# A change to a kernel

A Trainium2 kernel in Tile. Each change is traced through the code before it is run; then its result is given, and at the end why.

## The inputs

From the reference program:

~~~python
D_MODEL = 1024
BATCH = 1
SEQ = 128
DEPTH = 2
DEC_BATCH = 1
DEC_SEQ = 256
PAST_LEN = 128
GRID_W = 64
N_BRANCH = 4
BRANCH_W = 256
RET_HEADS = 4
RET_DK = 64
RET_DV = 64
S5_GROUPS = 16
S5_GROUP_CH = 16
S5_STATE = 64
GLA_HEADS = 4
GLA_DK = 32
GLA_DV = 64
GLA_RANK = 16
GLA_TAU = 16.0
NA_HEADS = 4
NA_DH = 64
NA_WIN_H = 8
NA_WIN_W = 16
D_FF = 4 * D_MODEL
CHUNK = 64
QBLOCK = 128
ROPE_BASE = 10000.0
EPS = 1e-6
IN_SIZES = (RET_HEADS * RET_DK, RET_HEADS * RET_DK, RET_HEADS * RET_DV, RET_HEADS * RET_DV,
            S5_GROUPS * S5_GROUP_CH,
            GLA_HEADS * GLA_DK, GLA_HEADS * GLA_DK, GLA_HEADS * GLA_DV, GLA_HEADS * GLA_DV, 2 * GLA_RANK,
            NA_HEADS * NA_DH, NA_HEADS * NA_DH, NA_HEADS * NA_DH)
D_IN = sum(IN_SIZES)
kernel_name = 'hybrid_diffusion_gated_branch_step'
_first_inputs = setup_inputs
_narrow_inputs = setup_inputs
~~~

The reference program's inputs, by name, type and shape:

~~~text
x_prompt: float32 [1, 128, 1024]
x_sample: float32 [1, 256, 1024]
c: float32 [1, 1024]
cache_na_k: float32 [1, 2, 128, 4, 64]
cache_na_v: float32 [1, 2, 128, 4, 64]
state_ret: float32 [1, 2, 2, 4, 64, 64]
state_s5: float32 [1, 2, 2, 16, 64, 2]
state_gla: float32 [1, 2, 2, 4, 32, 64]
c_ctx: float32 [1024]
w_ada: float32 [2, 1024, 6144]
b_ada: float32 [2, 6144]
g_norm: float32 [2, 4, 1024]
w_in: float32 [2, 1024, 2848]
ret_log_decay: float32 [2, 2, 4]
ret_gn: float32 [2, 256]
s5_lambda_re: float32 [2, 2, 16, 64]
s5_lambda_im: float32 [2, 2, 16, 64]
s5_log_dt: float32 [2, 2, 16]
s5_b_re: float32 [2, 2, 16, 64, 16]
s5_b_im: float32 [2, 2, 16, 64, 16]
s5_c_re: float32 [2, 2, 16, 16, 64]
s5_c_im: float32 [2, 2, 16, 16, 64]
s5_d: float32 [2, 256]
s5_w_glu: float32 [2, 256, 512]
s5_b_glu: float32 [2, 512]
gla_w_gate: float32 [2, 2, 16, 128]
gla_b_gate: float32 [2, 2, 128]
gla_gn: float32 [2, 256]
na_rpb: float32 [2, 4, 15, 31]
w_branch: float32 [2, 4, 256, 1024]
w_merge: float32 [2, 1024, 4096]
b_merge: float32 [2, 4096]
w_out: float32 [2, 1024, 1024]
w_mlp1: float32 [2, 1024, 4096]
w_mlp2: float32 [2, 4096, 1024]
~~~

## The kernel

This version passes the check below. Parts that the changes do not touch are left out, as marked.

~~~python
import math
from contextlib import ExitStack, contextmanager, nullcontext
from itertools import chain
import numpy as np
import concourse.bacc as bacc
import concourse.bass as bass
from concourse import bass_utils, mybir
from concourse.tile import TileContext
F32 = mybir.dt.float32
F32R = mybir.dt.float32r
I32 = mybir.dt.int32
U8 = mybir.dt.uint8
AF = mybir.ActivationFunctionType
ALU = mybir.AluOpType
ADD, SUB, MUL = ALU.add, ALU.subtract, ALU.mult
D = 1024
NCTX = 128
NLAT = 256
T = NCTX + NLAT
DEPTH = 2
KT = D // 128
EPS = 1e-6
G = 16
NB = T // 8
GRID_W = 64
_OFF = np.cumsum([0, 256, 256, 256, 256, 256, 128, 128, 256, 256, 32, 256, 256, 256])
O_RQ, O_RK, O_RV, O_RG, O_SU, O_GQ, O_GK, O_GV, O_GG, O_GLR, O_NQ, O_NK, O_NV = [int(o) for o in _OFF[:13]]
WARM = (1, 0, 0, 0, 8)
CUT1, CUT2 = 9, 9
PR_BG, PR_SET, PR_NORM = 150, 60, 400
RES_POOL = (2, 3, 4, 5, 6)
OUT_ORDER = ((0,), (2,), (1, 3), (5,), (4, 6), (7,))
OUT_POOL = (2, 5)
NORM_ORDER = "h r01 c0 c1 r2 f0 c2 f1 f2 r3 r4 l c3 r5 r6 r7 c4 f3 c5 f4 c7 f5 c6 f7 f6".split()
NW = 3
NPRE = 3
NRAW = 3
RAW4 = 4
LAG0, LAG1 = 2, 44
NA_RATE = 2
READ_LAG = 1
FOUR = ([((0, 1, 2), (k,)) for k in range(3)] + [((3,), range(3))] + [(range(4), (k,)) for k in range(3, 6)]
        + [((b,), (6, 7)) for b in range(4)])
C_GN, C_BADA, C_BMRG, C_BGLU, C_RGN, C_GGN, C_GB, C_RLC, C_RLB = 0, 32, 80, 112, 116, 118, 120, 122, 126
NCOL = 134
class Kernel:
    def __init__(self, ctx, tc, d):
        self.tc, self.nc, self.d = tc, tc.nc, d
        ent = ctx.enter_context
        self.sb = ent(tc.tile_pool(name="sb", bufs=1))
        self.ps = ent(tc.tile_pool(name="ps", bufs=1, space=bass.MemoryType.PSUM))
        self.n = 0
# ... lines 53 to 55 left out
        self.after = {}
# ... lines 57 to 64 left out
    def tile(self, tag, shape, dt=F32, bufs=1):
        self.n += 1
        return self.sb.tile(list(shape), dt, tag=tag, name=f"{tag}_{self.n}", bufs=bufs)
    def c1(self, shape=(128, T), dt=F32):
        return self.tile("c1", shape, dt, 4)
    def c3(self, shape, dt=F32):
        return self.tile("c3", shape, dt, 3)
    def g1(self, shape=(128, T), dt=F32):
        return self.tile("g1", shape, dt, 2)
    def g3(self, shape, dt=F32):
        return self.tile("g3", shape, dt, 3)
    def r3(self, shape, dt=F32):
        return self.tile("r3", shape, dt, 2)
    def mid(self, shape, dt=F32):
        return self.tile("mid", shape, dt, 3)
    def sm(self, shape, dt=F32):
        return self.tile("sm", shape, dt, 7)
    def few(self, n, dt=F32):
        return self.tile("few", [128, n], dt, 9)
    def row(self, tag, dt=F32, shape=(128, 8, T)):
        return self.tile(tag, shape, dt, 1)
    def psum(self, tag, shape, bufs):
        self.n += 1
        return self.ps.tile(list(shape), F32, tag=tag, name=f"{tag}_{self.n}", bufs=bufs)
    def mmps(self, n=T, p=128):
        return self.psum("mm", [p, n], 3)
    def xps(self, n=512, p=128):
        return self.psum("mx", [p, n], 3)
    def yps(self, n=512, p=128):
        return self.psum("my", [p, n], 2)
    def split(self, hi, lo, src):
        self.nc.scalar.copy(hi, src)
        self.nc.vector.tensor_tensor(lo, src, hi.bitcast(F32), op=SUB)
    def prefetch(self, n):
        nc = self.nc
        while len(self.loaded) < n and (self.stream or self.raws):
            self.load_raw()
            self.high()
            self.low()
    def high(self):
# ... lines 105 to 109 left out
        else:
            wh = self.tile("wh", [128, 1024], F32R, NW)
            wl = self.tile("wl", [128, 1024], F32R, NW)
# ... lines 113 to 116 left out
    def spare_w(self):
        return [self.r3([128, 1024], F32R) for _ in range(2)]
    def low(self):
        wh, wl, raw = self.half
        cols = raw.shape[-1]
        self.nc.vector.tensor_tensor(wl[:, :cols], raw, wh[:, :cols].bitcast(F32), op=SUB)
        self.loaded.append((wh, wl))
        self.load_raw()
    def load_raw(self):
        while self.stream and len(self.raws) < self.nraw:
            ap = self.stream.pop(0)
            raw = self.tile("wf", [128, 1024], bufs=NRAW)[:, :ap.shape[-1]]
            self.nc.sync.dma_start(raw, ap)
            self.raws.append(raw)
    def next_w(self, jobs=True):
        self.prefetch(NPRE)
        if jobs:
            self.step()
        return self.loaded.pop(0)
    def start(self, job, rate=1, later=0):
        self.jobs.append([job, rate, later])
        return job
    def piece(self, j):
        with self.background(j[2]) if j[2] else nullcontext():
            more = next(j[0], self) is not self
        if not more:
            self.jobs.remove(j)
        return more
    def step(self):
        for j in list(self.jobs):
            for _ in range(j[1]):
                if not self.piece(j):
                    break
    def finish(self, *jobs):
        while any(not jobs or j[0] in jobs for j in self.jobs):
            for j in list(self.jobs):
                if not jobs or j[0] in jobs:
                    self.piece(j)
    def mm3(self, out, lh, ll, rh, rl, start, stop):
        mm = self.nc.tensor.matmul
        mm(out, lh, rh, start=start, stop=False)
        mm(out, lh, rl, start=False, stop=False)
        mm(out, ll, rh, start=False, stop=stop)
    def gemm_a(self, out, xs, start=True, stop=True, m=128):
        wh, wl = self.next_w()
        for k, (xh, xl) in enumerate(xs):
            self.mm3(out, wh[:, k * m:(k + 1) * m], wl[:, k * m:(k + 1) * m], xh, xl,
                     start and k == 0, stop and k == len(xs) - 1)
    def gemm_first(self, xs, ordered=True):
        ps = [self.spare[0] if self.spare else self.mmps(), self.mmps(), self.mmps(), self.xps()[:, 0:T]]
# ... lines 167 to 191 left out
    def load(self, tag, name, shape, dt=F32, eng=None):
        t = self.tile(tag, shape, dt)
        (eng or self.nc.gpsimd).dma_start(t, self.d[name])
        return t
    def constants(self):
        nc = self.nc
        self.ident = self.load("ident", "c_ident", [128, 128], eng=nc.sync)
        self.ones = self.tile("ones", [128, 1])
        nc.vector.memset(self.ones, 1.0)
        self.negh = self.tile("negh", [128, 12])
        nc.vector.memset(self.negh, -0.5)
    def constants_late(self):
        nc = self.nc
        self.cent = self.load("cent", "c_cent", [128, 128], eng=nc.sync)
        self.perm = self.load("perm", "c_perm", [128, 128], eng=nc.sync)
        self.bones = self.load("bones", "c_bones", [128, 2], eng=nc.sync)
        gm = self.mid([128, 5, 32])
        nc.sync.dma_start(gm, self.d["c_gmask"])
        self.gmask = self.tile("gmask", [128, 5, 32], U8)
        nc.scalar.copy(self.gmask, gm)
    def exp_acc(self, out, x, n):
# ... lines 213 to 221 left out
        cs = [1.0 / math.factorial(i) for i in range(9)]
        v.tensor_scalar(p, r, cs[8], cs[7], op0=MUL, op1=ADD)
# ... lines 224 to 227 left out
        v.tensor_tensor(out, p, ki.bitcast(F32), op=MUL)
    def cmul(self, eng, ore, oim, are, aim, bre, bim, shape, tmp, conj=False):
        p, q = tmp(shape), tmp(shape)
        eng.tensor_tensor(ore, are, bre, op=MUL)
        eng.tensor_tensor(p, aim, bim, op=MUL)
        eng.tensor_tensor(oim, are, bim, op=MUL)
        eng.tensor_tensor(q, aim, bre, op=MUL)
        eng.tensor_tensor(ore, ore, p, op=ADD if conj else SUB)
        eng.tensor_tensor(oim, oim, q, op=SUB if conj else ADD)
    def s5_setup(self):
# ... lines 238 to 268 left out
        for _ in range(2):
# ... lines 270 to 290 left out
        coef = self.tile("s5coef", [128, 2, n])
# ... lines 292 to 299 left out
        mu = self.tile("s5mu", [128, 2, 2, n])
# ... lines 301 to 304 left out
        pw = self.tile("s5pw", [128, 2, n, 9])
        pv = self.tile("s5pv", [128, 2, n, 8])
# ... lines 307 to 316 left out
    def s5_part(self, l, c):
        a, dr = divmod(c, 2)
        o = dr * 8 + 2 * a
        return slice(o, o + 2), slice(l * 16 + o, l * 16 + o + 2)
# ... lines 321 to 332 left out
        for par in range(2):
# ... lines 334 to 360 left out
    def s5_readout(self, l, bc, bbd):
        nc, d = self.nc, self.d
        dg = self.tile("dg", [128, 2, 16])
# ... lines 364 to 399 left out
    def silu_c(self):
        nc = self.nc
        self.cb = [self.tile("fa", [128, D]), self.tile("fb", [128, 1536])[:, 0:D]]
        for g in range(2):
            cb, th = self.cb[g], self.mid([128, D])
            nc.sync.dma_start(cb, self.d["c2"][g:g + 1, :].to_broadcast([128, D]))
            nc.scalar.activation(th, cb, AF.Tanh, scale=0.5)
            nc.vector.scalar_tensor_tensor(cb, th, 1.0, cb, op0=ADD, op1=MUL)
    def layer_cols(self, l):
        cols = self.tile("cols", [128, NCOL], bufs=2)
        self.nc.sync.dma_start(cols, self.d["cols"][l])
        mod = self.tile("mod", [128, 48, 2], bufs=2)
        return cols, mod
    def ada_col(self, w, mod, n, turn):
        nc = self.nc
        for g in range(2):
            o = mod[:, n, g:g + 1]
            j = self.mid([128, D])
            if (turn + g) % 3 < 2:
                nc.vector.scalar_tensor_tensor(j, w, 0.5, self.cb[g], op0=MUL, op1=MUL, accum_out=o)
            else:
                nc.gpsimd.tensor_tensor(j, w, self.cb[g], op=MUL)
                nc.scalar.activation(j, j, AF.Copy, scale=0.5, accum_out=o)
    def ada(self, l, cm, first, count):
        nc = self.nc
        cols, mod = cm
        for n in range(first, first + count):
            w = self.r3([128, D])
            nc.sync.dma_start(w, self.d["w_ada"][l, n])
            self.ada_col(w, mod, n, 2 * n)
            yield
        fs = slice(first, first + count)
        b = cols[:, C_BADA + first:C_BADA + first + count].unsqueeze(2).to_broadcast([128, count, 2])
        nc.vector.tensor_tensor(mod[:, fs], mod[:, fs], b, op=ADD)
    def ada_load(self, t):
        ws = []
        for n in (2 * t, 2 * t + 1):
            if n < 12 and n % 3 == 0:
                self.w_rows = self.row("r" + "ABCD"[n // 3], shape=(128, 3, 4, 2, 128))
            w = self.w_rows[:, n % 3] if n < 12 else (self.r3 if n < 14 else self.mid)([128, 4, 2, 128])
            self.nc.sync.dma_start(w, self.d["w_ada0"][t, n % 2])
            ws.append(w)
        return ws
    def ada_first(self, rb):
        nc = self.nc
        self.cols, self.mod = cols, mod = self.cm[0]
        fb = self.tile("fb", [128, 1536])
        cs, sel = fb[:, 0:256].rearrange("p (k m) -> p k m", k=8), fb[:, 256:260]
# ... lines 448 to 455 left out
        for _ in range(3):
# ... lines 457 to 475 left out
        scale = self.tile("ma0", [128, 8, 2], bufs=2)
# ... lines 477 to 480 left out
        for t in range(KT):
            with self.first():
# ... lines 483 to 487 left out
                res = self.tile("fa", [128, D])[:, t * 128:(t + 1) * 128]
# ... lines 489 to 498 left out
    def mod_scale(self, tag, part, gn, plus1, half):
        v = self.nc.vector
        o = self.tile(tag, [128, 8, 2], bufs=2)
        gb = self.cols[:, C_GN + 8 * gn:C_GN + 8 * gn + 8].unsqueeze(2).to_broadcast([128, 8, 2])
        with self.first():
            v.scalar_tensor_tensor(o, self.mod[:, 8 * part:8 * part + 8], 1.0 if plus1 else 0.0, gb, op0=ADD, op1=MUL)
            if half:
                v.tensor_scalar(o, o, 0.5, None, op0=MUL)
        return o
    def colsum(self, ps, sq, first, last):
        for i in range(3):
            self.nc.tensor.matmul(ps[:, i * 128:(i + 1) * 128], sq[:, i * 128:(i + 1) * 128],
                                  self.ones.to_broadcast([128, 128]), start=first and i == 0, stop=last and i == 2)
    def sums(self, ps):
        return ps[:, 0:T].rearrange("p (i n) -> p i n", n=128)[:, :, 0]
    def rstd(self, src):
        r = self.few(3)
        self.nc.gpsimd.tensor_tensor(r, src, self.negh[:, 0:3], op=ALU.pow)
        return r
    def spread(self, r, out=None):
        out = self.xps() if out is None else out
        for i in range(3):
            self.nc.tensor.matmul(out[:, i * 128:(i + 1) * 128], r[:, i:i + 1].to_broadcast([128, 128]), self.ident,
                                  start=True, stop=True)
        return out[:, 0:T]
    def first(self):
        return self.tc.high_priority(PR_NORM)
    def no_sync(self, i, before):
        info = mybir.DependencyInfo(mybir.DependencyClass.NoSync, mybir.DependencyReason.DATA)
        self.tc.add_manual_dep(i, before, info, reason="order")
    def traced(self):
        return self.nc.cur_bb.bb.instructions
    @contextmanager
    def in_order(self):
        traced = self.traced()
        n = len(traced)
        yield
        nc = self.nc
        last = {e.engine: None for e in (nc.tensor, nc.vector, nc.scalar, nc.gpsimd)}
        for j, i in enumerate(traced[n:], n):
            if i.engine in last and (i.engine != nc.tensor.engine or j >= self.dry):
                if last[i.engine]:
                    self.no_sync(i, last[i.engine])
                last[i.engine] = i.name
        self.after = last
    @contextmanager
    def background(self, later):
        traced = self.traced()
        n = len(traced)
        self.tc.cur_priority += later
        yield
        self.tc.cur_priority -= later
        for i in traced[n:]:
            if self.after.get(i.engine):
                self.no_sync(i, self.after[i.engine])
    def hold(self):
        e = (self.nc.vector.engine, self.nc.scalar.engine, self.nc.gpsimd.engine)
        self.after = {i.engine: i.name for i in self.traced() if i.engine in e}
# ... lines 557 to 561 left out
        for c, cs in ((0, slice(0, NCTX)), (1, slice(NCTX, T))):
# ... lines 563 to 570 left out
    def run_dry(self, x):
        self.dry = len(self.traced())
        self.spare = (self.mmps(), x) if x is not None else None
    def warm(self, n):
        if self.spare:
            ps, x = self.spare
            for _ in range(n):
                self.nc.tensor.matmul(ps, self.loaded[0][0][:, 0:128], x, start=True, stop=True)
    def norm_first(self, x, tmp):
        nc = self.nc
        ps = self.xps()
# ... lines 582 to 587 left out
        self.ms = self.tile("ms", [128, 3], bufs=2)
# ... lines 589 to 592 left out
    def add_residual(self, ks, e):
        for k in ks:
            e.tensor_tensor(self.m[:, k], self.m[:, k], self.rb1[e is self.nc.vector], op=MUL)
        for k in ks:
            e.tensor_tensor(self.x[:, k], self.x[:, k], self.m[:, k], op=ADD)
    def residual(self, a, more):
# ... lines 599 to 619 left out
        rb = self.spread(r1)
# ... lines 621 to 625 left out
        q, b, v2, ms = self.few(3), self.few(3), self.few(3), self.tile("ms", [128, 3], bufs=2)
# ... lines 627 to 629 left out
        v.tensor_tensor(ms, self.sums(t2), b, op=MUL)
# ... lines 631 to 633 left out
        rb = self.spread(self.rstd(v2))
        self.warm(WARM[4])
        return rb
    def apply_norm(self, rb, scale, shift, order, fast=0, late=()):
        nc = self.nc
        V, P, A = nc.vector, nc.gpsimd, nc.scalar
# ... lines 640 to 642 left out
        def c(k):
            for g, cs in groups:
                V.scalar_tensor_tensor(u[:, k, cs], x[:, k, cs], scale[:, k, g:g + 1], rb[:, cs], op0=MUL, op1=MUL)
            for g, cs in groups:
                if g and k == fast:
                    V.tensor_scalar(hh[:, k, cs], u[:, k, cs], shift[:, k, g:g + 1], None, op0=ADD)
                else:
                    A.activation(hh[:, k, cs], u[:, k, cs], AF.Identity, bias=shift[:, k, g:g + 1])
        def f(k):
            for g, cs in groups:
                V.scalar_tensor_tensor(hl[:, k, cs], u[:, k, cs], shift[:, k, g:g + 1], hh[:, k, cs].bitcast(F32),
                                       op0=ADD, op1=SUB)
        def h():
            self.extra += late
            self.high()
        def r(*ks):
            self.add_residual(ks, P if ks[0] in RES_POOL else V)
# ... lines 660 to 662 left out
    def gate_silu(self, o, hs):
        nc = self.nc
        for i in range(2):
            ps = self.mmps()
            self.gemm_a(ps, hs)
            th = self.c1()
            nc.scalar.activation(th, ps, AF.Tanh, scale=0.5)
            nc.vector.scalar_tensor_tensor(o[:, i], th, 1.0, ps, op0=ADD, op1=MUL)
    def gemm_v(self, o, hs):
        nc = self.nc
        ps = [self.mmps(256) for _ in range(3)]
# ... lines 674 to 684 left out
    def put_branches(self):
        self.brh, self.brl = self.row("rE", F32R), self.row("rX", F32R)
        for br in (1, 3, 0, 2):
            for i in range(2):
                self.split(self.brh[:, 2 * br + i], self.brl[:, 2 * br + i], self.out[br][:, i])
    def head_norm(self, o, gate, gn):
        nc = self.nc
        vps = self.xps()
        for i in range(2):
            ps = self.xps()
            nc.tensor.matmul(ps[:, 0:T], self.cent, o[:, i], start=True, stop=True)
            sq = self.c1()
            nc.scalar.activation(sq, ps[:, 0:T], AF.Square)
            nc.vector.tensor_copy(o[:, i], ps[:, 0:T])
            for j in range(3):
                nc.tensor.matmul(vps[:, i * 6 + 2 * j:i * 6 + 2 * j + 2], sq[:, j * 128:(j + 1) * 128], self.bones,
                                 start=True, stop=True)
        r = self.few(12)
        nc.vector.tensor_scalar(r, vps[:, 0:12], EPS, None, op0=ADD)
        nc.gpsimd.tensor_tensor(r, r, self.negh, op=ALU.pow)
        for i in range(2):
            ps = self.xps()
            for j in range(3):
                for par in range(2):
                    c = i * 6 + 2 * j + par
                    nc.tensor.matmul(ps[64 * par:64 * par + 64, j * 128:(j + 1) * 128], r[:, c:c + 1].to_broadcast([128, 64]),
                                     self.ident, start=True, stop=True)
            nc.vector.tensor_tensor(o[:, i], o[:, i], ps[:, 0:T], op=MUL)
            nc.vector.scalar_tensor_tensor(o[:, i], o[:, i], gn[:, i:i + 1], gate[:, i], op0=MUL, op1=MUL)
    def s5_in(self, l, first):
# ... lines 715 to 723 left out
        self.u8 = self.tile("u8", [128, G, NB])
# ... lines 725 to 731 left out
        vs, xs = vx[:, 0], vx[:, 1]
# ... lines 733 to 753 left out
        vs, xs = self.s5_vx[:, 0], self.s5_vx[:, 1]
        xbd = self.row("rB", shape=(128, 2, 2, 16, NB))
        for par in range(2):
# ... lines 757 to 780 left out
        for par in range(2):
# ... lines 782 to 839 left out
    def gla_in(self, l, hs):
# ... lines 841 to 857 left out
        ps = self.mmps()
        self.gemm_a(ps, hs)
        nc.scalar.mul(self.gq, ps, 32 ** -0.5)
        ps = self.mmps()
        self.gemm_a(ps, hs)
        nc.scalar.copy(self.gk, ps)
        ps = self.mmps(T, 32)
        self.gemm_a(ps, hs, m=32)
# ... lines 866 to 875 left out
        nc.scalar.activation(az, az, AF.Exp, scale=-1.0)
        nc.scalar.activation(az, az, AF.Ln, bias=1.0)
        rs = self.g3([128, 774])
        nc.gpsimd.memset(rs, 1.0)
        nc.gpsimd.memset(rs.rearrange("p (a n) -> p a n", n=129)[:, :, 0:1], 0.0)
        for dr in range(2):
            nc.vector.tensor_tensor(la[:, dr, :, 1:129], la[:, dr, :, 1:129],
                                    az[:, dr].rearrange("p (a b) -> p a b", b=128), op=SUB)
        nc.vector.tensor_tensor_scan(cum, rs, la.rearrange("p a b c -> p (a b c)"), 0.0, MUL, ADD)
    def gla_mix(self, l):
        nc = self.nc
        V, P, A = nc.vector, nc.gpsimd, nc.scalar
        cum, v = self.gcum, self.gv
        q, k = self.gq, self.gk
        qbd = self.qbd
        own = self.ra[:, 0:1536].rearrange("p (i h n) -> p i h n", i=3, h=4)
        far = self.ra[:, 1536:2560].rearrange("p (i h n) -> p i h n", i=2, h=4)
        near = self.gnear
        heads = [slice(32 * h, 32 * h + 32) for h in range(4)]
        def grams(ps, kx, i, w, flip):
            for b in range(128 // w):
                o = i * 128 + w * (b ^ flip)
                nc.tensor.matmul(ps[w * b:w * b + w], kx[:, i * 128 + w * b:i * 128 + w * b + w], qbd[:, :, o:o + w],
                                 start=True, stop=True, tile_position=(0, w * b))
        def decays(lv):
            s = 1 << lv
            nb = 64 // s
            sh = [128, 3, nb, s]
# ... lines 904 to 912 left out
            V.tensor_tensor(e5[:, 1, :, :, 0], em, eb[:, :, :, 0], op=SUB)
            A.activation(ex, ex, AF.Exp, scale=1.0 / 16.0)
            return ex
        for h in range(4):
            A.copy(qbd[heads[h], h], q[heads[h]])
        ex = decays(0)
        ps = self.xps()
        for i in range(3):
            grams(ps[:, i * 128:(i + 1) * 128], k, i, 32, 0)
        A.mul(near, ps[:, 0:T].rearrange("p (a n) -> p a n", n=32), 2.0)
        yield
        for lv in range(7):
            nxt = decays(lv + 1) if lv < 6 else None
            kx = self.g1()
            V.tensor_tensor(kx, k, ex[:, 0], op=MUL)
            for h in range(4):
                V.tensor_tensor(qbd[heads[h], h], q[heads[h]], ex[heads[h], 1], op=MUL)
            ex = nxt
            if lv < 6:
                ps = self.xps()
                for i in range(3):
                    grams(ps[:, i * 128:(i + 1) * 128], kx, i, 32, lv // 5)
                pv = ps[:, 0:T].rearrange("p (a n) -> p a n", n=32)
                if lv < 5:
                    V.copy_predicated(near, self.gmask[:, lv].unsqueeze(1).to_broadcast([128, 12, 32]), pv)
                else:
                    for b in range(4):
                        r, c = slice(32 * b, 32 * b + 32), slice(32 * (b ^ 1), 32 * (b ^ 1) + 32)
                        A.copy(own[r, :, :, c], pv[r].rearrange("p (i h) n -> p i h n", h=4))
            else:
                for i in range(3):
                    ps = self.xps(256)
                    grams(ps, kx, i, 64, 1)
                    for b in range(2):
                        r, c = slice(64 * b, 64 * b + 64), slice(64 - 64 * b, 128 - 64 * b)
                        A.copy(own[r, i, :, c], ps[r].rearrange("p (h n) -> p h n", h=4))
            yield
        for b in range(4):
            r = slice(32 * b, 32 * b + 32)
            A.copy(own[r, :, :, r], near[r].rearrange("p (i h) n -> p i h n", h=4))
        sh = [128, 3, 128]
        fi, eb = cum[:, 0, :, 1:129], cum[:, 1, :, 0:128]
# ... lines 955 to 958 left out
        V.tensor_tensor(qf[:, 1].rearrange("p (i s) -> p i s", i=3), ee, eb, op=SUB)
        A.activation(kf[:, 0], kf[:, 0], AF.Exp, scale=1.0 / 16.0)
        A.activation(kf[:, 1].rearrange("p (i s) -> p i s", i=3), eb, AF.Exp, scale=1.0 / 16.0)
        A.activation(qf[:, 0].rearrange("p (i s) -> p i s", i=3), fi, AF.Exp, scale=1.0 / 16.0)
        A.activation(qf[:, 1], qf[:, 1], AF.Exp, scale=1.0 / 16.0)
        V.tensor_tensor(kf, kf, k.unsqueeze(1).to_broadcast([128, 2, T]), op=MUL)
        V.tensor_tensor(qf, qf, q.unsqueeze(1).to_broadcast([128, 2, T]), op=MUL)
        tot = self.tile("tot", [128, 2])
        A.activation(tot[:, 0:1], cum[:, 0, 1, 128:129], AF.Exp, scale=1.0 / 16.0)
        A.activation(tot[:, 1:2], cum[:, 1, 2, 128:129], AF.Exp, scale=1.0 / 16.0)
        s0 = self.g3([128, 2, 256])
        P.dma_start(s0, self.d["st_gla"][l])
        for kt, qt, dr in ((1, 2, 0), (2, 1, 1)):
            cs = slice(qt * 128, (qt + 1) * 128)
            for h in range(4):
                A.copy(qbd[heads[h], h, cs], qf[heads[h], dr, cs])
            ps = self.xps()
            nc.tensor.matmul(ps, kf[:, dr, kt * 128:(kt + 1) * 128], qbd[:, :, cs], start=True, stop=True)
            A.copy(far[:, kt - 1], ps.rearrange("p (h n) -> p h n", n=128))
        yield
        for dr in range(2):
            ps = self.xps()
            nc.tensor.transpose(ps[:, 0:128], kf[:, dr, 0:128], self.ident)
            kt = self.g1([128, 128])
            A.copy(kt, ps[:, 0:128])
            ps = self.xps()
            nc.tensor.matmul(ps[:, 0:256], kt, v[:, 0], start=True, stop=True)
            so = self.g1([128, 256])
            A.copy(so, ps[:, 0:256])
            P.dma_start(self.d["o_gla"][l, dr], so)
        V.tensor_scalar(qf[:, 0, 256:384], qf[:, 0, 256:384], tot[:, 0:1], None, op0=MUL)
        V.tensor_scalar(qf[:, 1, 128:256], qf[:, 1, 128:256], tot[:, 1:2], None, op0=MUL)
        o = self.g3([128, 2, T])
        tl = [slice(i * 128, (i + 1) * 128) for i in range(3)]
        for pr in range(2):
            ps = self.xps()
            for dr in range(2):
                nc.tensor.matmul(ps[:, 128:384], s0[:, dr, pr * 128:(pr + 1) * 128], qf[:, dr, 128:384],
                                 start=dr == 0, stop=False)
            for par in range(2):
                h = 2 * pr + par
                r = slice(64 * par, 64 * par + 64)
                hv = v[:, :, h * 64:(h + 1) * 64]
                for i in range(3):
                    nc.tensor.matmul(ps[r, tl[i]], hv[:, i], own[:, i, h], start=False, stop=False)
                for i in (1, 2):
                    nc.tensor.matmul(ps[r, tl[3 - i]], hv[:, i], far[:, i - 1, h], start=False, stop=i == 2)
            A.copy(o[:, pr], ps[:, 0:T])
        yield
        self.head_norm(o, self.gg, self.ggn_h)
        yield
        self.out[2] = o
    def ret_in(self, hs):
        nc = self.nc
        ft = self.row("rD", shape=(128, 3072))
        f = [ft[:, i * 768:(i + 1) * 768] for i in range(4)]
        rope = self.r3([128, 2, NLAT])
        nc.sync.dma_start(rope, self.d["c_rope"])
        self.rq, self.rk = (a.rearrange("p (a n) -> p a n", a=2) for a in f[0:2])
        self.rv = f[2].rearrange("p (a n) -> p a n", a=3)
        self.rg = f[3].rearrange("p (a n) -> p a n", a=2)
        for dst, sc in ((self.rq, 1.0), (self.rk, 0.125)):
            for pr in range(2):
                ps = self.mmps()
                self.gemm_a(ps, hs)
                raw = dst[:, pr]
                nc.scalar.mul(raw, ps, sc)
                pp = self.xps()
                nc.tensor.matmul(pp[:, 0:NLAT], self.perm, raw[:, NCTX:T], start=True, stop=True)
                m, c = self.c1([128, NLAT]), self.c1([128, NLAT])
                nc.vector.tensor_tensor(m, pp[:, 0:NLAT], rope[:, 1], op=MUL)
                nc.vector.tensor_tensor(c, raw[:, NCTX:T], rope[:, 0], op=MUL)
                nc.vector.tensor_tensor(raw[:, NCTX:T], c, m, op=ADD)
        self.gemm_v(self.rv, hs)
        self.gate_silu(self.rg, hs)
    def ret_mix(self, l):
        nc = self.nc
        V, A = nc.vector, nc.scalar
        v, q, k = self.rv, self.rq, self.rk
        rs = self.tile("rs", [128, 768])
        s0 = rs[:, 0:512].rearrange("p (a d n) -> p a d n", a=2, d=2)
        sout = rs[:, 512:768].rearrange("p (a d n) -> p a d n", a=2, d=2)
        nc.gpsimd.dma_start(s0, self.d["st_ret"][l])
        u = self.ra[:, 2560:2817]
        nc.gpsimd.dma_start(u, self.d["c_up"])
        for pr in range(2):
            lg = [self.cols[:, C_RLC + 2 * dr + pr:C_RLC + 2 * dr + pr + 1] for dr in range(2)]
            tb = self.r3([128, 768])
            qt = tb[:, 0:512].rearrange("p (d n) -> p d n", d=2)
            kt = tb[:, 512:768].rearrange("p (d n) -> p d n", d=2)
            A.activation(qt[:, 0], u[:, 1:257], AF.Exp, scale=lg[0])
            A.activation(qt[:, 1], u[:, 256:0:-1], AF.Exp, scale=lg[1])
            A.activation(kt[:, 0], u[:, 127::-1], AF.Exp, scale=lg[0])
            A.activation(kt[:, 1], u[:, 0:128], AF.Exp, scale=lg[1])
            V.tensor_tensor(qt, qt, q[:, pr, NCTX:T].unsqueeze(1).to_broadcast([128, 2, NLAT]), op=MUL)
            V.tensor_tensor(kt, kt, k[:, pr, 0:NCTX].unsqueeze(1).to_broadcast([128, 2, NCTX]), op=MUL)
            for dr in range(2):
                ps = self.xps(128)
                nc.tensor.transpose(ps, kt[:, dr], self.ident)
                kx = self.c1([128, 128])
                A.copy(kx, ps)
                ps = self.xps(128)
                nc.tensor.matmul(ps, kx, v[:, 0, pr * 128:(pr + 1) * 128], start=True, stop=True)
                for par in range(2):
                    r = slice(64 * par, 64 * par + 64)
                    A.copy(sout[r, pr, dr], ps[r, 64 * par:64 * par + 64])
            yield
            po = self.yps()
            for dr in range(2):
                nc.tensor.matmul(po[:, 128:384], s0[:, pr, dr], qt[:, dr], start=dr == 0, stop=False)
            for par in range(2):
                h = 2 * pr + par
                r = slice(64 * par, 64 * par + 64)
                b = [self.cols[:, C_RLB + 4 * dr + h:C_RLB + 4 * dr + h + 1] for dr in range(2)]
                rd, rn = self.c1(), self.c1()
                V.tensor_scalar(rd, self.delta, 0.0, b[0], op0=ALU.max, op1=MUL)
                V.tensor_scalar(rn, self.delta, 0.0, b[1], op0=ALU.min, op1=MUL)
                V.tensor_tensor(rd, rd, rn, op=SUB)
                A.activation(rd, rd, AF.Exp)
                V.tensor_tensor(rd[:, 128:256], rd[:, 128:256], self.ident, op=ADD)
                pc = self.xps(128)
                nc.tensor.matmul(pc, k[r, pr, 0:NCTX], q[r, pr, 0:NCTX], start=True, stop=True)
                ps = self.xps()
                for n, i in enumerate((2, 1)):
                    nc.tensor.matmul(ps[:, n * 256:(n + 1) * 256], k[r, pr, i * 128:(i + 1) * 128], q[r, pr, NCTX:T],
                                     start=True, stop=True)
                sl = self.r3([128, 640])
                V.tensor_tensor(sl[:, 512:640], pc, rd[:, 128:256], op=MUL)
                for n in range(2):
                    V.tensor_tensor(sl[:, n * 256:(n + 1) * 256], ps[:, n * 256:(n + 1) * 256],
                                    rd[:, n * 128:n * 128 + 256], op=MUL)
                hv = v[:, :, h * 64:(h + 1) * 64]
                nc.tensor.matmul(po[r, 0:128], hv[:, 0], sl[:, 512:640], start=False, stop=False)
                nc.tensor.matmul(po[r, 128:384], hv[:, 2], sl[:, 0:256], start=False, stop=False)
                nc.tensor.matmul(po[r, 128:384], hv[:, 1], sl[:, 256:512], start=False, stop=True)
            A.copy(q[:, pr], po[:, 0:T])
            yield
        nc.gpsimd.dma_start(self.d["o_ret"][l], sout)
        self.head_norm(q, self.rg, self.rgn_h)
        yield
        self.out[0] = q
    def na_in(self, l, hs, first):
        nc = self.nc
        self.ft = self.row("rE", shape=(128, 3072))
        self.nk = self.tile("fa", [128, 2, 512])
        fb = self.tile("fb", [128, 1536])
        self.nq = fb[:, 0:768].rearrange("p (a n) -> p a n", a=2)
        self.nv = fb[:, 768:1536].rearrange("p (a n) -> p a n", a=3)
        nc.gpsimd.dma_start(self.nk[:, :, T:512], self.d["na_k"][l])
        for i in range(2):
            ps = first[i] if i < len(first) else self.mmps()
            if i >= len(first):
                self.gemm_a(ps, hs)
            with self.first():
                nc.scalar.mul(self.nq[:, i], ps, 0.125)
            if i < len(first) and l == 0:
                self.behind = self.traced()[-1].name
        for pr in range(2):
            ps = self.mmps()
            self.gemm_a(ps, hs)
            with self.first():
                nc.scalar.copy(self.nk[:, pr, 0:T], ps)
        self.gemm_v(self.nv, hs)
        nc.gpsimd.dma_start(self.d["o_nk"][l], self.nk[:, :, 0:NCTX])
        nc.gpsimd.dma_start(self.d["o_nv"][l], self.nv[:, 0])
    def na_mix(self, l):
        nc = self.nc
        V, A = nc.vector, nc.scalar
        q, k, v = self.nq, self.nk, self.nv
        cv = self.ft[:, 2694:2950]
        nc.gpsimd.dma_start(cv, self.d["na_v"][l])
        rb = self.row("rB", shape=(128, 3072))
        unit = 0
        for pr in range(2):
            for i in range(3):
                for par in range(2):
                    h = 2 * pr + par
                    r = slice(64 * par, 64 * par + 64)
                    n = 384 if i else 128
                    o = 1024 * (unit % 3)
                    unit += 1
                    s, pT, bias = rb[:, o:o + n], rb[:, o + 384:o + 384 + n], rb[:, o + 768:o + 1024]
                    ps = self.yps()
                    nc.tensor.matmul(ps[:, 0:n], q[r, pr, 128 * i:128 * (i + 1)], k[r, pr, 128:512] if i else k[r, pr, 0:128],
                                     start=True, stop=True)
                    if i:
                        nc.sync.dma_start(bias, self.d["na_bias"][l, pr, :, par, i - 1])
                        V.tensor_tensor(s[:, 0:256], ps[:, 0:256], bias, op=ADD)
                        A.copy(s[:, 256:384], ps[:, 256:384])
                    else:
                        A.copy(s, ps[:, 0:n])
                    mx, sm, rs = self.few(1), self.few(1), self.few(1)
                    V.tensor_reduce(mx, s, axis=mybir.AxisListType.X, op=ALU.max, negate=True)
                    A.activation(s, s, AF.Exp, bias=mx, accum_out=sm)
                    V.reciprocal(rs, sm)
                    V.tensor_scalar(s, s, rs, None, op0=MUL)
                    yield
                    pt = self.yps()
                    for j in range(n // 128):
                        nc.tensor.transpose(pt[:, j * 128:(j + 1) * 128], s[:, j * 128:(j + 1) * 128], self.ident)
                    A.copy(pT, pt[:, 0:n])
                    vs = [v[:, 1], v[:, 2], cv] if i else [v[:, 0]]
                    for j, lv in enumerate(vs):
                        nc.tensor.matmul(pt[r, 384:512], lv[:, h * 64:(h + 1) * 64], pT[:, j * 128:(j + 1) * 128],
                                         start=j == 0, stop=j == len(vs) - 1)
                    A.copy(q[r, pr, 128 * i:128 * (i + 1)], pt[r, 384:512])
                    yield
        self.out[3] = q
    def gates(self, tag, j, hs):
        nc = self.nc
        gt = self.row(tag)
        for e in range(2):
            for n in range(4):
                ps = self.mmps()
                self.gemm_a(ps, hs)
                c = n * 8 + 2 * j + e
                nc.scalar.activation(gt[:, e * 4 + n], ps, AF.Tanh, scale=0.5, bias=self.bmrg_h[:, c:c + 1])
        return gt
    def up(self, dt, gt, mgh, mgl):
        nc = self.nc
        wh, wl = self.next_w(jobs=False)
        us = []
        for n in range(4):
            ps = self.mmps()
            for k in range(2):
                ws = slice((2 * n + k) * 128, (2 * n + k + 1) * 128)
                self.mm3(ps, wh[:, ws], wl[:, ws], self.brh[:, 2 * n + k], self.brl[:, 2 * n + k], k == 0, k == 1)
            u = self.c1()
            with self.first():
                nc.vector.scalar_tensor_tensor(u, gt[:, (dt % 2) * 4 + n], 1.0, ps, op0=ADD, op1=MUL)
            us.append(u)
        nc.gpsimd.tensor_tensor(us[0], us[0], us[1], op=ADD)
        nc.gpsimd.tensor_tensor(us[2], us[2], us[3], op=ADD)
        nc.vector.tensor_tensor(us[0], us[0], us[2], op=ADD)
        self.split(mgh[:, dt], mgl[:, dt], us[0])
    def mixers(self, l, hs, hook, first):
        first = self.s5_in(l, first or self.gemm_first(hs))
        hook("s5")
        self.na_in(l, hs, first)
        na = self.start(self.na_mix(l), NA_RATE)
        self.gla_in(l, hs)
        self.gemm_v(self.gv, hs)
# ... lines 1201 to 1230 left out
    def out_proj(self, l, mg):
        nc, d = self.nc, self.d
        self.x = self.row("rX")
        for k in range(KT):
            nc.sync.dma_start(self.x[:, k], d["x"][k] if l == 0 else d["x_mid"][k])
        g1 = self.mod_scale("mg1", 2, 1, False, True)
        self.m = self.row("rE")
        a = self.row("rB")
        with ExitStack() as chain:
            for k in range(KT):
                ps = self.mmps()
                if k == KT - 3:
                    self.finish()
                    self.extra.append(self.spare_w())
                self.gemm_a(ps, mg)
                if k >= KT - 3:
# ... lines 1247 to 1254 left out
            with self.first():
                rb = self.residual(a, True)
                self.hh, self.hl = self.row("hh", F32R), self.row("hl", F32R)
                return self.apply_norm(rb, *norm, NORM_ORDER, late=[self.spare_w()])
    def mlp_up(self, half, hs):
        nc = self.nc
# ... lines 1261 to 1274 left out
    def mlp_down(self, half, hh, norm):
        nc = self.nc
        f = self.m
        if half == 1:
            g2 = self.mod_scale("mg2", 5, 3, False, False)
            a = self.row("hl")
        with ExitStack() as chain:
# ... lines 1282 to 1321 left out
    def norm(self, l, part):
        self.cols, self.mod = self.cm[l]
        return (self.mod_scale(f"ma{part}", part + 1, 2 * part // 3, True, False), self.mod[:, 8 * part:8 * part + 8])
# ... lines 1325 to 1344 left out
    def _half(self, tag, c, n):
        o = self.tile(tag, [128, n], bufs=2)
        self.nc.vector.tensor_scalar(o, self.cols[:, c:c + n], 0.5, None, op0=MUL)
        return o
    def weights(self, l):
        d = self.d
        out = list(d["w_in"][l, i] for i in range(22))
        out = out[0:2] + out[8:14] + out[2:4] + [d["w_glr"][l]] + out[4:8] + out[14:]
        mrg = [d["w_merge"][l, i] for i in range(32)]
        br = [d["w_branch"][l, i] for i in range(8)]
        out += mrg[0:16] + br[0:2] + mrg[16:24] + br[2:4] + mrg[24:32] + br[4:8]
        out += [d["w_out"][l, i] for i in range(8)]
        for half in range(2):
            out += [d["w_mlp1"][l, half * 16 + i] for i in range(16)]
            out += [d["w_mlp2"][l, half, k, s] for k in range(8) for s in range(2)]
        return out
# ... lines 1361 to 1404 left out
def body(tc, d):
    with ExitStack() as ctx:
        dram = ctx.enter_context(tc.tile_pool(name="dram", bufs=1, space=bass.MemoryType.DRAM))
        for k, s in SCRATCH.items():
            d[k] = dram.tile(list(s), F32, tag=k, name=k)
        Kernel(ctx, tc, d).run()
def _blocks(w):
    k, n = w.shape
    return np.ascontiguousarray(w.reshape(k // 128, 128, n // 128, 128).transpose(2, 1, 0, 3)).reshape(n // 128, 128, k)
# ... lines 1414 to 1438 left out
    for lv in range(5):
# ... lines 1440 to 1443 left out
def _bias_index():
    t = np.arange(NLAT)
    r, c = t // GRID_W, t % GRID_W
    cs = np.clip(c - 8, 0, GRID_W - 16)
    ok = (c[None] >= cs[:, None]) & (c[None] < cs[:, None] + 16)
    ri = r[None] - r[:, None] + 7
    ci = np.clip(c[None] - c[:, None] + 15, 0, 30)
    return np.where(ok, ri * 31 + ci, 15 * 31)
def layout(i):
# ... lines 1453 to 1459 left out
    L = DEPTH
    def colz(v):
        return v.reshape(-1, 128).T
# ... lines 1463 to 1477 left out
    def tok(w):
        return w.reshape(2, 4, 128, 256).transpose(0, 2, 1, 3).reshape(2, 128, 1024)
    def wi(l, o, n):
        return i["w_in"][l][:, o:o + n]
# ... lines 1482 to 1503 left out
    def st(v):
        return v.reshape(L, 2, 8, 2, 64).transpose(3, 4, 0, 1, 2).reshape(128, L * 16)
# ... lines 1506 to 1522 left out
    for par in range(2):
# ... lines 1524 to 1536 left out
OUTS = {
# ... lines 1538 to 1540 left out
SCRATCH = {
# ... lines 1542 to 1544 left out
def unlayout(r):
    y = r["o_x"].reshape(D, T).T
    nk = r["o_nk"].transpose(0, 3, 2, 1).reshape(DEPTH, NCTX, 4, 64)
    nv = r["o_nv"].reshape(DEPTH, NCTX, 4, 64)
    ret = r["o_ret"].reshape(DEPTH, 2, 64, 2, 2, 64).transpose(0, 4, 3, 1, 2, 5).reshape(DEPTH, 2, 4, 64, 64)
    s5 = r["o_s5"].reshape(DEPTH, 2, 64, 2, 2, 8).transpose(0, 4, 5, 1, 2, 3).reshape(DEPTH, 2, 16, 64, 2)
    gl = r["o_gla"].reshape(DEPTH, 2, 4, 32, 4, 64)
    gl = np.stack([gl[:, :, h, :, h] for h in range(4)], 2)
    c = np.ascontiguousarray
    return (c(y[None, :NCTX]), c(y[None, NCTX:]), c(nk[None]), c(nv[None]), c(ret[None]), c(s5[None]), c(gl[None]))
def kernel(**inputs):
# ... lines 1556 to 1558 left out
    for k, v in a.items():
        d[k] = nc.dram_tensor(k, list(v.shape), mybir.dt.from_np(v.dtype), kind="ExternalInput").ap()
    for k, s in OUTS.items():
        d[k] = nc.dram_tensor(k, list(s), F32, kind="ExternalOutput").ap()
# ... lines 1563 to 1569 left out
~~~

## The check

Each version is built for the chip and then run in the instruction-level simulator with its race detector on. The run must end, and the outputs must be finite and agree with the reference within bounds. A version can fail by a data race, a semaphore race, a deadlock, NaN or inf, wrong values, a read of memory that it has not written, or a refusal by the build. The simulator fills memory that was never written with NaN and refuses most reads of bytes that still belong to an earlier tile. Tile gives a tile its slot at its first write; tiles of one tag take their slots in the order in which the code first writes them, while other ready work may be reordered; a deadlock over slots is found when the kernel is built.

## Change 1, to the kernel above

~~~diff
--- before.py
+++ after.py
@@ -37,7 +37,7 @@
 NRAW = 3
 RAW4 = 4
 LAG0, LAG1 = 2, 44
-NA_RATE = 2
+NA_RATE = 1
 READ_LAG = 1
 FOUR = ([((0, 1, 2), (k,)) for k in range(3)] + [((3,), range(3))] + [(range(4), (k,)) for k in range(3, 6)]
         + [((b,), (6, 7)) for b in range(4)])
@@ -995,14 +995,12 @@
             for dr in range(2):
                 nc.tensor.matmul(ps[:, 128:384], s0[:, dr, pr * 128:(pr + 1) * 128], qf[:, dr, 128:384],
                                  start=dr == 0, stop=False)
-            for par in range(2):
-                h = 2 * pr + par
-                r = slice(64 * par, 64 * par + 64)
-                hv = v[:, :, h * 64:(h + 1) * 64]
-                for i in range(3):
-                    nc.tensor.matmul(ps[r, tl[i]], hv[:, i], own[:, i, h], start=False, stop=False)
-                for i in (1, 2):
-                    nc.tensor.matmul(ps[r, tl[3 - i]], hv[:, i], far[:, i - 1, h], start=False, stop=i == 2)
+            for i, other in ((0, False), (1, False), (2, False), (1, True), (2, True)):
+                for par in range(2):
+                    h = 2 * pr + par
+                    o2, a = (tl[3 - i], far[:, i - 1, h]) if other else (tl[i], own[:, i, h])
+                    nc.tensor.matmul(ps[64 * par:64 * par + 64, o2], v[:, i, h * 64:(h + 1) * 64], a,
+                                     start=False, stop=other and i == 2)
             A.copy(o[:, pr], ps[:, 0:T])
         yield
         self.head_norm(o, self.gg, self.ggn_h)
@@ -1066,9 +1064,19 @@
             po = self.yps()
             for dr in range(2):
                 nc.tensor.matmul(po[:, 128:384], s0[:, pr, dr], qt[:, dr], start=dr == 0, stop=False)
+            r = [slice(64 * par, 64 * par + 64) for par in range(2)]
+            pc, ps, sl = self.xps(256), [self.xps() for _ in range(2)], []
+            def gram(o, par, i):
+                cs = slice(NCTX, T) if i else slice(0, NCTX)
+                nc.tensor.matmul(o, k[r[par], pr, i * 128:(i + 1) * 128], q[r[par], pr, cs], start=True, stop=True)
+            gram(pc[:, 0:128], 0, 0)
+            gram(ps[1][:, 0:256], 1, 2)
+            gram(ps[0][:, 0:256], 0, 2)
+            gram(pc[:, 128:256], 1, 0)
+            gram(ps[0][:, 256:512], 0, 1)
+            gram(ps[1][:, 256:512], 1, 1)
             for par in range(2):
                 h = 2 * pr + par
-                r = slice(64 * par, 64 * par + 64)
                 b = [self.cols[:, C_RLB + 4 * dr + h:C_RLB + 4 * dr + h + 1] for dr in range(2)]
                 rd, rn = self.c1(), self.c1()
                 V.tensor_scalar(rd, self.delta, 0.0, b[0], op0=ALU.max, op1=MUL)
@@ -1076,21 +1084,17 @@
                 V.tensor_tensor(rd, rd, rn, op=SUB)
                 A.activation(rd, rd, AF.Exp)
                 V.tensor_tensor(rd[:, 128:256], rd[:, 128:256], self.ident, op=ADD)
-                pc = self.xps(128)
-                nc.tensor.matmul(pc, k[r, pr, 0:NCTX], q[r, pr, 0:NCTX], start=True, stop=True)
-                ps = self.xps()
-                for n, i in enumerate((2, 1)):
-                    nc.tensor.matmul(ps[:, n * 256:(n + 1) * 256], k[r, pr, i * 128:(i + 1) * 128], q[r, pr, NCTX:T],
-                                     start=True, stop=True)
-                sl = self.r3([128, 640])
-                V.tensor_tensor(sl[:, 512:640], pc, rd[:, 128:256], op=MUL)
+                sl.append(self.r3([128, 640]))
+                V.tensor_tensor(sl[par][:, 512:640], pc[:, par * 128:(par + 1) * 128], rd[:, 128:256], op=MUL)
                 for n in range(2):
-                    V.tensor_tensor(sl[:, n * 256:(n + 1) * 256], ps[:, n * 256:(n + 1) * 256],
+                    V.tensor_tensor(sl[par][:, n * 256:(n + 1) * 256], ps[par][:, n * 256:(n + 1) * 256],
                                     rd[:, n * 128:n * 128 + 256], op=MUL)
-                hv = v[:, :, h * 64:(h + 1) * 64]
-                nc.tensor.matmul(po[r, 0:128], hv[:, 0], sl[:, 512:640], start=False, stop=False)
-                nc.tensor.matmul(po[r, 128:384], hv[:, 2], sl[:, 0:256], start=False, stop=False)
-                nc.tensor.matmul(po[r, 128:384], hv[:, 1], sl[:, 256:512], start=False, stop=True)
+            yield
+            for i, cs, ss in ((0, slice(0, 128), slice(512, 640)), (2, slice(128, 384), slice(0, 256)),
+                              (1, slice(128, 384), slice(256, 512))):
+                for par in range(2):
+                    h = 2 * pr + par
+                    nc.tensor.matmul(po[r[par], cs], v[:, i, h * 64:(h + 1) * 64], sl[par][:, ss], start=False, stop=i == 1)
             A.copy(q[:, pr], po[:, 0:T])
             yield
         nc.gpsimd.dma_start(self.d["o_ret"][l], sout)
@@ -1128,41 +1132,49 @@
         cv = self.ft[:, 2694:2950]
         nc.gpsimd.dma_start(cv, self.d["na_v"][l])
         rb = self.row("rB", shape=(128, 3072))
-        unit = 0
-        for pr in range(2):
-            for i in range(3):
+        for u in range(6):
+            pr, i = divmod(u, 3)
+            n = 384 if i else 128
+            qs = slice(128 * i, 128 * (i + 1))
+            w = [rb[:, o:o + 1024] for o in (0, 1024)]
+            s = [t[:, 0:n] for t in w]
+            ps = [self.yps() for _ in w]
+            for par in range(2):
+                r = slice(64 * par, 64 * par + 64)
+                nc.tensor.matmul(ps[par][:, 0:n], q[r, pr, qs], k[r, pr, 128:512] if i else k[r, pr, 0:128],
+                                 start=True, stop=True)
+            for par in range(2):
+                if i:
+                    bias = rb[:, 2048 + 256 * (2 * (u % 2) + par):][:, 0:256]
+                    nc.sync.dma_start(bias, self.d["na_bias"][l, pr, :, par, i - 1])
+                    V.tensor_tensor(s[par][:, 0:256], ps[par][:, 0:256], bias, op=ADD)
+                    A.copy(s[par][:, 256:384], ps[par][:, 256:384])
+                else:
+                    A.copy(s[par], ps[par][:, 0:n])
+            mx, sm, rs = self.few(2), self.few(2), self.few(2)
+            for par in range(2):
+                c = slice(par, par + 1)
+                V.tensor_reduce(mx[:, c], s[par], axis=mybir.AxisListType.X, op=ALU.max, negate=True)
+                A.activation(s[par], s[par], AF.Exp, bias=mx[:, c], accum_out=sm[:, c])
+            for par in range(2):
+                c = slice(par, par + 1)
+                V.reciprocal(rs[:, c], sm[:, c])
+                V.tensor_scalar(s[par], s[par], rs[:, c], None, op0=MUL)
+            yield
+            pt = [self.yps() for _ in w]
+            pT = [t[:, 384:384 + n] for t in w]
+            for par in range(2):
+                for j in range(n // 128):
+                    nc.tensor.transpose(pt[par][:, j * 128:(j + 1) * 128], s[par][:, j * 128:(j + 1) * 128], self.ident)
+                A.copy(pT[par], pt[par][:, 0:n])
+            vs = [v[:, 1], v[:, 2], cv] if i else [v[:, 0]]
+            for j, lv in enumerate(vs):
                 for par in range(2):
                     h = 2 * pr + par
-                    r = slice(64 * par, 64 * par + 64)
-                    n = 384 if i else 128
-                    o = 1024 * (unit % 3)
-                    unit += 1
-                    s, pT, bias = rb[:, o:o + n], rb[:, o + 384:o + 384 + n], rb[:, o + 768:o + 1024]
-                    ps = self.yps()
-                    nc.tensor.matmul(ps[:, 0:n], q[r, pr, 128 * i:128 * (i + 1)], k[r, pr, 128:512] if i else k[r, pr, 0:128],
-                                     start=True, stop=True)
-                    if i:
-                        nc.sync.dma_start(bias, self.d["na_bias"][l, pr, :, par, i - 1])
-                        V.tensor_tensor(s[:, 0:256], ps[:, 0:256], bias, op=ADD)
-                        A.copy(s[:, 256:384], ps[:, 256:384])
-                    else:
-                        A.copy(s, ps[:, 0:n])
-                    mx, sm, rs = self.few(1), self.few(1), self.few(1)
-                    V.tensor_reduce(mx, s, axis=mybir.AxisListType.X, op=ALU.max, negate=True)
-                    A.activation(s, s, AF.Exp, bias=mx, accum_out=sm)
-                    V.reciprocal(rs, sm)
-                    V.tensor_scalar(s, s, rs, None, op0=MUL)
-                    yield
-                    pt = self.yps()
-                    for j in range(n // 128):
-                        nc.tensor.transpose(pt[:, j * 128:(j + 1) * 128], s[:, j * 128:(j + 1) * 128], self.ident)
-                    A.copy(pT, pt[:, 0:n])
-                    vs = [v[:, 1], v[:, 2], cv] if i else [v[:, 0]]
-                    for j, lv in enumerate(vs):
-                        nc.tensor.matmul(pt[r, 384:512], lv[:, h * 64:(h + 1) * 64], pT[:, j * 128:(j + 1) * 128],
-                                         start=j == 0, stop=j == len(vs) - 1)
-                    A.copy(q[r, pr, 128 * i:128 * (i + 1)], pt[r, 384:512])
-                    yield
+                    nc.tensor.matmul(pt[0][64 * par:64 * par + 64, 384:512], lv[:, h * 64:(h + 1) * 64],
+                                     pT[par][:, j * 128:(j + 1) * 128], start=j == 0, stop=j == len(vs) - 1)
+            A.copy(q[:, pr, qs], pt[0][:, 384:512])
+            yield
         self.out[3] = q
     def gates(self, tag, j, hs):
         nc = self.nc
~~~

### Trace

1. The hunks, in order.
- `NA_RATE` 2 to 1: one `na_mix` piece per `step()`.
- `gla_mix`: ten matmuls into one `xps` tile ("mx") reordered, `par` innermost.
- `ret_mix`, first part: six gram matmuls hoisted; `pc = self.xps(256)` plus two `self.xps()`, all tag "mx" (bufs 3).
- `ret_mix`, second part: `sl` becomes a list of two `r3` tiles (bufs 2); a new `yield`; the `po` ("my") matmuls move after it.
- `na_mix`: both heads of a pair per unit; two `yps` tiles at once ("my", bufs 2); new offsets in `rb` ("rB"); `few(2)`.

2. `gla_mix`: do the flags still accumulate correctly? The first matmul has `start=dr == 0` with 128 output partitions, so it clears the bits of the bank on all four quadrants and writes columns 128:384. The list gives (0,F): columns 0:128, bits clear, overwrite, par 0 on partitions 0:64 and par 1 on 64:128. (1,F) and (2,F) add into 128:256 and 256:384. (1,T) adds `far[:, 0, h]` with `v[:, 1]` into `tl[2]`; (2,T) adds `far[:, 1, h]` with `v[:, 2]` into `tl[1]`. These are the old operands. `stop` falls on (2,T) once per partition half. For `other` False the conditional evaluates only `own`. Operands all start at partition 0, so these are column tiles of one row tile. Closed.

3. `ret_mix` grams: which row tile writes which bank? `k[r[par], ...]` and `q[r[par], ...]` start at partition 0 for par 0 and 64 for par 1, K = 64, so these are row tiles 0 and 64. Every output spans 128 partitions. The order is:
- g1 `pc[:, 0:128]`, row 0, N 128
- g2 `ps[1][:, 0:256]`, row 64
- g3 `ps[0][:, 0:256]`, row 0
- g4 `pc[:, 128:256]`, row 64
- g5 `ps[0][:, 256:512]`, row 0
- g6 `ps[1][:, 256:512]`, row 64

`ps[0]` is written only from row 0 and `ps[1]` only from row 64. `pc` is one tile of 256 fp32 columns, 1 KiB per partition, padded to one bank. It receives g1 from row tile 0 and g4 from row tile 64, on the same four quadrants. In the old code each par had its own `pc = self.xps(128)`, and reuse of a slot went through release by the VectorE reader.

4. Does anything order g4 after g1 completes? The Trainium skill, "PSUM — Partial Sum Buffer", states that different row tiles cannot access one bank at the same time, that software must synchronise them, and that such a pair raised error 1004. g1 and g4 write disjoint columns of one tile on one engine, so no data dependence joins them; two TensorE instructions get queue order only under Tile. The Trainium skill, "TensorE: Matmul & The Clock Gate", states that matmuls start and end in program order, while those on different row groups run concurrently. That gives this chain if issue follows the trace: g3 shares row 0 with g1 and g4 shares row 64 with g2, so g4 starts no earlier than g3, and g3 needs the array rows that g1 held. On the array this spacing probably separates g1 from g4. It is a timing argument, with no semaphore behind it.

5. Does the issue order stay as traced? `pc`, `ps[1]`, `ps[0]` take the three "mx" slots in first-write order g1, g2, g3. Before them the `dr` loop used four "mx" tiles, freed by ScalarE copies. When `pc` has its slot and `ps[1]` waits for one, g4 is ready: its tile exists and `q`, `k` are written. g4 is no first write, so it may be moved directly behind g1. Whether `background` or `in_order` pins this depends on `mixers`, lines 1201 to 1230, which are left out. `background` as printed adds edges only to `self.after[i.engine]`, not between these matmuls. On either order the printed lines hold no wait between g1 and g4: an unordered pair of writes from two row tiles into one bank and quadrant.

6. Values of the grams: each has `start=True, stop=True`, so clearing bits loses nothing. g5 holds i = 1 in columns 256:512 and g3 holds i = 2 in 0:256, matching the old `enumerate((2, 1))`. `ps` is rebound from the earlier loop without harm.

7. Slots in `ret_mix`. "mx": three tiles live, all read before the new `yield`, so none is held across it. "r3", bufs 2: `tb`, `sl[0]`, `sl[1]`. `tb` is last read by the `po[:, 128:384]` matmuls on `qt`, traced before, so `sl[1]` takes its slot. Both `sl` stay live across the `yield`; another job's `r3` tile, such as `w` in `ada`, waits until the `po` matmuls run. Those need only `sl`, `v` and `po`, so the printed lines show no cycle. `po` now holds one "my" slot across a `yield`. An `na_mix` half piece traced there needs two "my" tiles; `pt[0]` is released only after par 1's matmuls, which need `pT[1]` from `pt[1]`. `pt[1]` can wait for `po`, which depends on nothing in `na_mix`. Whether the jobs overlap is in the left-out `mixers`. A deadlock is possible, not shown.

8. `po` matmuls: (i=0) overwrites columns 0:128 with bits cleared by the first matmul; i = 2 and 1 accumulate in 128:384; `stop=i == 1` per half. K is 128, column tiles 0 and 64. Equal to the old sums.

9. `na_mix` offsets: `s[0]` 0:384, `pT[0]` 384:768, `s[1]` 1024:1408, `pT[1]` 1408:1792. Bias with `i` nonzero: u=1 gives 2560 and 2816, u=2 gives 2048 and 2304, u=4 as u=2, u=5 as u=1; the highest end is 3072, the row's width. No overlap, and each bias is written by its DMA before the add.

10. `na_mix` PSUM: scores from row tiles 0 and 64 go to `ps[0]` and `ps[1]`, separate tiles and banks, read before the `yield`. Transposes use 128 rows. In `pt[0][..., 384:512]` the two groups interleave, but par 0 covers quadrants 0 and 1 and par 1 covers 2 and 3, so each `start=j == 0` clears only its own quadrants. `A.copy(pT[0], pt[0][:, 0:n])` shares the bank with these matmuls: par 0 reads `pT[0]` and so waits for it, and par 1 follows under Tile's same-bank serialisation. `A.copy(q[:, pr, qs], ...)` reads 128 written partitions, after both score matmuls read `q`. `mx`, `sm`, `rs` columns are written before being read. With `NA_RATE = 1`, twelve pieces replace twenty-four at rate 2, the same number of steps.

11. Weighing. Values and indices agree throughout. The one hazard in printed lines is `pc`, written by `gram(pc[:, 0:128], 0, 0)` and `gram(pc[:, 128:256], 1, 0)` from different row tiles in one bank, separated only by two matmuls of queue order that the scheduler may alter. It occurs at pr = 0 of layer 0. A slot deadlock on "r3" or "my" would come earlier, at build, but rests on unseen lines. The forecast is a PSUM bank conflict, with a pass possible if the spacing counts as order.

Verdict before the run: it fails with a data race (chance of passing: 36 in 100).

### Result

The version failed with a data race.

~~~text
PsumBankConflict: PSUM bank conflict (core 0): PE WRITE(mx_487_2733) and the earlier PE WRITE(mx_487_2733) both use PSUM bank 0, partitions 0-31, and nothing orders them: the earlier instruction is PE instruction #1137 and engine PE is only synchronized with PE instructions through #1124. PSUM collision: two Tensor Engine matmuls from different row tiles (stationary operands at SBUF partitions 0 and 64, tiling mode 64x128) write the same PSUM bank quadrant (partitions 0-127 and 0-127) without ordering. The PE array runs different row tiles of one tiling mode concurrently; on trn2 this is NRT error 1004 (PSUM_COLLISION) at 4 or more fp32 columns per matmul and silently wrong sums at 1-2 columns.
Prior Instruction I-2736 :  PE Matmult wait:S[Activation_49]>=243 out=[dt.float32@mx_487_2733_set:[[256, 128], [1, 128]]] in=[dt.float32@rD_285_1596_set:[[3072, 64], [1, 128]], dt.float32@rD_285_1596_set+768:[[3072, 64], [1, 128]]] start_tensor_calc=True stop_tensor_calc=True tile_size=(64, 128) tile_position=(0, 0) 
Current Instruction I-2739 :  PE Matmult out=[dt.float32@mx_487_2733_set+128:[[256, 128], [1, 128]]] in=[dt.float32@rD_285_1596_set+196608:[[3072, 64], [1, 128]], dt.float32@rD_285_1596_set+197376:[[3072, 64], [1, 128]]] start_tensor_calc=True stop_tensor_calc=True tile_size=(64, 128) tile_position=(64, 0)  update:S[PE_49]+=3
~~~

## Trying a fix

Steps 3 to 5 found this: `mx_487_2733` is `pc`; I-2736 at `tile_position=(0, 0)` is g1, and I-2739 at offset 128 and `tile_position=(64, 0)` is g4. Each head's `pc` gram needs its own "mx" tile, as the `ps` grams already have.

~~~diff
--- before.py
+++ after.py
@@ -1066,12 +1066,10 @@
                 nc.tensor.matmul(po[:, 128:384], s0[:, pr, dr], qt[:, dr], start=dr == 0, stop=False)
             r = [slice(64 * par, 64 * par + 64) for par in range(2)]
-            pc, ps, sl = self.xps(256), [self.xps() for _ in range(2)], []
+            ps, sl = [self.xps() for _ in range(2)], []
             def gram(o, par, i):
                 cs = slice(NCTX, T) if i else slice(0, NCTX)
                 nc.tensor.matmul(o, k[r[par], pr, i * 128:(i + 1) * 128], q[r[par], pr, cs], start=True, stop=True)
-            gram(pc[:, 0:128], 0, 0)
             gram(ps[1][:, 0:256], 1, 2)
             gram(ps[0][:, 0:256], 0, 2)
-            gram(pc[:, 128:256], 1, 0)
             gram(ps[0][:, 256:512], 0, 1)
             gram(ps[1][:, 256:512], 1, 1)
@@ -1085,6 +1083,8 @@
                 A.activation(rd, rd, AF.Exp)
                 V.tensor_tensor(rd[:, 128:256], rd[:, 128:256], self.ident, op=ADD)
+                pc = self.xps(128)
+                gram(pc, par, 0)
                 sl.append(self.r3([128, 640]))
-                V.tensor_tensor(sl[par][:, 512:640], pc[:, par * 128:(par + 1) * 128], rd[:, 128:256], op=MUL)
+                V.tensor_tensor(sl[par][:, 512:640], pc, rd[:, 128:256], op=MUL)
                 for n in range(2):
                     V.tensor_tensor(sl[par][:, n * 256:(n + 1) * 256], ps[par][:, n * 256:(n + 1) * 256],
~~~

Every gram bank now has one row tile, and a slot passes to the other only after VectorE has read it. Four "mx" tiles share three slots, but head 0's reads are traced before head 1's `pc` is first written and depend on nothing later, so no cycle arises. The four hoisted grams stay. The main risk left is a slot deadlock through `po` or `sl` held across the new `yield`, which rests on left-out lines; a pass is likely. Chance of passing: 82 in 100.

The patched version passed the check.

The pass confirms that a separate "mx" tile for each head's K = 64 context gram removes the conflict. It also rules out, for this build, the slot deadlock that the forecast feared; nothing was run on a chip. The patch cures the fault and keeps four grams hoisted. It takes both context grams out of the hoisted group: head 0's is now traced after the four, and head 1's is traced after head 0's products and needs a slot freed. No other printed place needs the same mend.

## Why change 1 failed

The Trainium skill, "PSUM — Partial Sum Buffer", and the message give the rule: different row tiles may not access one bank and quadrant at once, and software must synchronise them. Before the change a separate `pc = self.xps(128)` per `par` protected these lines. This is a chip hazard: both sources give error 1004 at the width written here. Whether the two matmuls traced between the pair hide it was not run.

The trace in hindsight. Step 3 decided it by finding two row tiles in the bank of `pc`; step 5 found no wait between them. The result settles step 11's doubt: queue order alone does not count as ordering here, though the message does not show which matmuls were issued between the pair. The operand offsets confirm pr = 0; layer 0 is likely but unnamed. Step 4's spacing argument and step 5's reordering of g4 were guesses that no run shows. Steps 5 and 7 rested in part on the left-out `mixers`. The slot deadlock of step 7 did not occur: the failing version built, and the patched version passes while it keeps `po` and both `sl` across the `yield`.

To carry over. When a change packs the outputs of several matmuls with K below 128 into one PSUM tile, list the start partition of each matmul's operands. Two row tiles of one tiling mode writing the same bank and quadrant need separate PSUM tiles, or a real wait or an explicit drain between them; disjoint columns, and queue order among matmuls of that mode, are not ordering.
